# A change to a kernel

A Trainium2 kernel in raw Bass. Each change is traced through the code before it is run; then its result is given, and at the end why.

## The inputs

From the reference program:

~~~python
D_MODEL = 1024
BATCH = 1
SEQ = 256
DEPTH = 2
N_CONV_LAYERS = DEPTH // 2
N_MLA_LAYERS = DEPTH - N_CONV_LAYERS
CONV_WIDTH = 3
V_HEAD_DIM = 128
N_HEADS = D_MODEL // V_HEAD_DIM
QK_NOPE_DIM = 128
QK_ROPE_DIM = 64
KV_LORA_RANK = D_MODEL // 4
Q_LORA_RANK = 3 * D_MODEL // 8
D_FF = -(-8 * D_MODEL // (3 * 256)) * 256
ROPE_THETA = 10000.0
RMS_EPS = 1e-6
Q_BLOCK = 128
DEPTH_2 = 1
CHUNK = 64
LEFT_CHUNKS = 8
A_HEADS = 8
A_HEAD_DIM = 64
A_WIDTH = A_HEADS * A_HEAD_DIM
REL_CLIP = 128
B_HEADS = 4
B_HEAD_DIM = 128
B_WIDTH = B_HEADS * B_HEAD_DIM
CONV_K = 4
PEER_HEADS = 8
N_KEYS = 128
N_EXPERTS = N_KEYS * N_KEYS
PEER_TOPK = 16
D_KEY = 256
PEER_BLOCK = 128
EPS = 1e-6
IN_SIZES = [A_WIDTH, A_WIDTH, A_WIDTH, 2 * B_WIDTH, B_WIDTH, B_WIDTH, B_HEADS, B_HEADS, D_MODEL, D_MODEL]
IN_COLS = sum(IN_SIZES)
_drawn_inputs = setup_inputs
def setup_inputs(seed=0):
    out = dict(first_inputs(seed))
    for name, value in second_inputs(seed + 1).items():
        if name != "x":
            out[name + "_2"] = value
    return out
def setup_inputs(seed=0):
    import zlib
    import numpy as np
    out = dict(_drawn_inputs(seed))
    spreads = {}
    factors = {'conv_ffn_norm_g': 5.12,
     'kv_norm_g': 8.0,
     'kv_latent_norm_g': 8.0,
     'mla_norm_g': 8.0,
     'mla_q_norm_g': 8.0,
     'mla_ffn_norm_g': 5.635,
     'b_ada_2': 3.042,
     'norm1_g_2': 8.0,
     'conv_b_2': 200.0,
     'b_igate_2': 64.0,
     'rel_bias_2': 8.0,
     'mlstm_norm_g_2': 29.341,
     'norm2_g_2': 21.28,
     'final_g_2': 21.281}
    for name, (base, spread) in spreads.items():
        noise = np.random.default_rng([zlib.crc32(name.encode()), seed]).standard_normal(out[name].shape)
        drawn = base * np.exp(spread * noise) if base else spread * noise
        out[name] = __import__('jax').numpy.asarray(drawn.astype(out[name].dtype))
    for name, factor in factors.items():
        out[name] = (out[name] * factor).astype(out[name].dtype)
    return out
~~~

## The kernel

This version passes the check below. Parts that the changes do not touch are left out, as marked.

~~~python
from contextlib import ExitStack
import numpy as np
import concourse.bass as bass
from concourse import mybir
ALU = mybir.AluOpType
ACT = mybir.ActivationFunctionType
F32 = mybir.dt.float32
F32R = mybir.dt.float32r
U32 = mybir.dt.uint32
I32 = mybir.dt.int32
AX = mybir.AxisListType.X
P = 128
T = 256
TB = T // P
D = 1024
DC = D // P
# ... lines 17 to 23 left out
MLA_SCALE = float(NOPE + ROPE) ** -0.5
CW = 3
CK = 4
AH, AHD = 8, 64
# ... lines 28 to 35 left out
RING = 3
LEAD = 2
STAGES = [("conv_in", 3 * DC), ("conv_out", DC), ("ffn1", 3 * FT), ("latent", 7), ("uq", 6), ("ukv", 4),
          ("attn_out", DC), ("ffn2", 3 * FT), ("proj", 45), ("branch", DC), ("mix_out", DC),
          ("peer_q", 2 * PH), ("peer", 2 * NK)]
FIRST = {}
BLOCKS = 0
for _name, _count in STAGES:
    FIRST[_name] = BLOCKS
    BLOCKS += _count
MOD_BANK = (FIRST["ffn2"] + 2) % RING
# ... lines 47 to 52 stand in the diff
                      ("final", DC), ("norm1", DC), ("norm2", DC), ("final2", DC), ("mlstm", BH), ("c", DC),
                      ("b_ada", 6 * DC), ("conv_w", CW * DC), ("conv2_w", CK * 2 * BH), ("conv2_b", 2 * BH),
                      ("inv_freq", 1)]:
    GAIN[_name] = GAINS
    GAINS += _count
def block_no(const, trip=None, per_trip=1):
    return (const, trip, per_trip)
# ... lines 60 to 83 left out
def build(nc, stream, ada, gains, consts, positions, x_in, band_bias, gate_bias, sub_keys, out, put_off):
    with ExitStack() as ctx:
        place = [(nc.sbuf_base + 63) // 64 * 64]
        def sem(name):
            return ctx.enter_context(nc.semaphore(name))
# ... lines 89 to 101 left out
        xh = sb("xh", [P, DC, T], F32R)
        xl = sb("xl", [P, DC, T], F32R)
# ... lines 104 to 108 left out
        cols = sb("cols", [P, 4])
        csilu = sb("csilu", [P, DC])
        sd = sb("sd", [P, T])
        rs = sb("rs", [P, T])
# ... lines 113 to 142 left out
        cv = sb("cv", [P, 3, T])
        sg = sb("sg", [P, T])
        hid = sb("hid", [P, T])
# ... lines 146 to 180 left out
        bias = sb("bias", [P, AH, 3 * P])
# ... lines 182 to 199 left out
        wk = ctx.enter_context(nc.psum_tensor("wk", [P, 4, 512], F32))
# ... lines 201 to 206 left out
        block_used = sem("block_used")
# ... lines 208 to 212 left out
        summed = sem("summed")
        rooted = sem("rooted")
        scaled = sem("scaled")
        normed_hi = sem("normed_hi")
        normed = sem("normed")
        gate_copied = sem("gate_copied")
        gated = sem("gated")
        conved = sem("conved")
# ... lines 221 to 226 stand in the diff
        hid_lo = sem("hid_lo")
        lat_read = sem("lat_read")
        uq_read = sem("uq_read")
        ukv_read = sem("ukv_read")
        angles = sem("angles")
# ... lines 232 to 243 left out
        ada_added = sem("ada_added")
# ... lines 245 to 294 left out
        def const(name):
            a, b = CONST[name]
            return cst[:, a:b]
        def gain(name, k=0):
            return gv[:, GAIN[name] + k:GAIN[name] + k + 1]
# ... lines 300 to 306 stand in the diff
        def attention_base(kind):
            return 0 if kind == "latent" else HEADS
        block = ctx.enter_context(nc.Block())
        CONST_LOADS = 3
        @block.sync
        def _(sp):
# ... lines 313 to 328 left out
        def _(pool):
            pool.wait_ge(csilu_ready, 1)
            for n in range(6 * DC):
                part, k = divmod(n, DC)
                wait(pool, ada_added, n - 1)
                pool.dma_start(ada_w[:, n % 2], ada[k * P:(k + 1) * P, part * D:(part + 1) * D]).then_inc(ada_in[n % 2], 16)
            pool.wait_ge(mod_summed, 6)
            pool.dma_start(bias[:], band_bias).then_inc(band_in, 16)
# ... lines 337 to 351 left out
        def _(pe):
# ... lines 353 to 360 left out
            def features(blk, bank, ah, al, first_wait=None):
                ready(blk)
                for c in range(DC):
                    if first_wait is not None:
                        pe.wait_ge(normed, first_wait + c + 1)
                    mm = three(wk[:, bank, 0:T], piece(wh, blk, c * P, c * P + P), piece(wl, blk, c * P, c * P + P),
                               ah[:, c], al[:, c], c == 0, c == DC - 1)
                mm.then_inc(block_used, 1)
            def tokens(blk, bank, ah, al, n, first_wait=None):
                ready(blk)
                for c in range(DC):
                    if first_wait is not None:
                        pe.wait_ge(normed, first_wait + c + 1)
                    for b in range(TB):
                        mm = three(wk[:, bank, b * P:b * P + n], ah[:, c, b * P:(b + 1) * P], al[:, c, b * P:(b + 1) * P],
# ... lines 376 to 378 left out
            def norm_sum(name, c):
                if c == 0:
                    wait(pe, rooted, NORM_NO[name])
                pe.wait_ge(squares, squares_before(name) + c + 1)
                n = NORMS[NORM_NO[name]][1]
                mm = pe.matmul(wk[:, 3, 0:T], const("ones"), sq[:, c], start=c == 0, stop=c == n - 1)
                if c == n - 1:
                    mm.then_inc(summed, 1)
            def norm_sums(name, first=0):
                for c in range(first, NORMS[NORM_NO[name]][1]):
                    norm_sum(name, c)
            pe.wait_ge(const_in, 16 * CONST_LOADS)
            norm_sums("conv")
            def conv_tile(c, blk, first):
                wait(pe, gate_copied, c)
                features(blk, 0, xh, xl, normed_before("conv") if first else None)
                wait(pe, gated, c)
                features(after(blk, 1), 1, xh, xl)
                wait(pe, conved, c)
                features(after(blk, 2), 2, xh, xl)
# ... lines 399 to 401 left out
            def add_out(stage, ah, al, done, count, norm):
                for c in range(DC):
                    blk = block_no(FIRST[stage] + c)
                    if c == 0:
                        pe.wait_ge(done, count)
                    wait(pe, res_add, added[stage] + c - 2 if c >= RING else 0)
# ... lines 408 to 414 stand in the diff
                for j in range(part * DC, (part + 1) * DC):
                    mm = pe.matmul(wk[:, MOD_BANK, j:j + 1], ada_acc[:, part, (j % DC) * P:(j % DC + 1) * P],
                                   const("ones")[:, 0:1], start=True, stop=True)
                mm.then_inc(mod_summed, 1)
            def ffn(stage, norm, turn):
                first = FIRST[stage]
                base = turn * FT
                def w2(blk, j, start, stop):
                    ready(blk)
                    pe.wait_ge(hid_lo, base + j + 1)
                    for o in range(DC):
                        mm = three(acc_tile(o), piece(wh, blk, o * P, o * P + P), piece(wl, blk, o * P, o * P + P),
                                   hidh[:], hidl[:], start and o % 2 == 0, stop, skip=True)
# ... lines 428 to 438 stand in the diff
                with pe.Fori(2, FT) as j:
                    triple(j, block_no(first - 1, j), False)
                w2(block_no(first + 3 * FT - 1), FT - 1, False, True)
            ffn("ffn1", "ffn1", 0)
            norm_sums("mla")
            base = normed_before("mla")
            for k in range(7):
                blk = block_no(FIRST["latent"] + k)
                wait(pe, lat_read, k - 2)
                if k == 0:
                    features(blk, blk[0] % RING, xh, xl, base)
                elif k < 4:
                    features(blk, blk[0] % RING, xh, xl)
                elif k == 4:
                    features(blk, blk[0] % RING, yh, yl, base + DC)
                else:
                    features(blk, blk[0] % RING, yh, yl)
            norm_sums("qlat")
            pe.wait_ge(normed, normed_before("qlat") + QC)
            for k in range(6):
# ... lines 459 to 461 left out
                for t in range(2):
                    for c in range(QC):
                        at = (t * QC + c) * P
                        mm = three(wk[:, k % RING, t * T:(t + 1) * T], piece(wh, blk, at, at + P), piece(wl, blk, at, at + P),
                                   lath[:, KC + c], latl[:, KC + c], c == 0, c == QC - 1)
                mm.then_inc(block_used, 1)
                if k == 0:
                    norm_sums("kvlat")
            pe.wait_ge(normed, normed_before("kvlat") + KC)
            pe.wait_ge(uq_read, 6)
            for k in range(4):
# ... lines 473 to 476 left out
                if k < 2:
                    for t in range(4):
                        for c in range(KC):
                            at = c * 512 + t * P
                            mm = three(wk[:, b + t // 2, (t % 2) * T:(t % 2 + 1) * T], piece(wh, blk, at, at + P),
                                       piece(wl, blk, at, at + P), lath[:, c], latl[:, c], c == 0, c == KC - 1)
                else:
                    for t in range(TB):
                        for c in range(KC):
                            mm = three(wk[:, b + t], lath[:, c, t * P:(t + 1) * P], latl[:, c, t * P:(t + 1) * P],
# ... lines 487 to 489 left out
            def attention(kind, beside=None):
                h0 = attention_base(kind)
                def scores(i):
                    if kind == "band":
                        pe.wait_ge(masked, TB * (h0 + i))
                        r = AHD * (i % 2)
                        for b in range(TB):
                            mm = pe.matmul(wk[:, 3, b * P:b * P + (b + 1) * P], qa[r:r + AHD, i // 2, b * P:(b + 1) * P],
# ... lines 498 to 500 left out
                    for b in range(TB):
# ... lines 502 to 504 left out
                        bank = wk[:, unit % 3, 0:n]
# ... lines 506 to 511 left out
                def turn(i):
# ... lines 513 to 539 left out
                for i in range(HEADS):
                    if kind == "band":
                        beside(i, 0)
                    if i + 1 < HEADS:
                        scores(i + 1)
                    turn(i)
                    if kind == "band":
                        beside(i, 1)
                    if i >= 1:
                        mix(i - 1)
                mix(HEADS - 1)
            pe.wait_ge(ukv_read, 4)
            pe.wait_ge(trig, 3)
            attention("latent")
            add_out("attn_out", yh, yl, mixed_lo, HEADS, "ffn2")
            for part in range(4):
                mod_sums(part)
            ffn("ffn2", "ffn2", 1)
            norm_sums("final")
            for part in range(4, 6):
                mod_sums(part)
            norm_sums("mix")
            pe.wait_ge(mod_ready, 1)
            base = normed_before("mix")
            def proj(k):
                blk = block_no(FIRST["proj"] + k)
                bank = blk[0] % RING
                if k == 0:
                    tokens(blk, bank, xh, xl, 2 * BH, base)
                elif 9 <= k < 17:
# ... lines 570 to 575 left out
                    for b in range(TB):
                        for c in range(2):
                            mm = three(wk[:, b], xh[:, 2 * s + c, b * P:(b + 1) * P], xl[:, 2 * s + c, b * P:(b + 1) * P],
# ... lines 579 to 581 left out
                else:
# ... lines 583 to 588 left out
                    features(blk, bank, xh, xl)
# ... lines 590 to 637 left out
            for k in range(DC):
# ... lines 639 to 641 left out
                for s in range(2):
                    for c in range(4):
                        at = (4 * s + c) * P
                        mm = three(wk[:, 2 * (k % 2) + s, 0:T], piece(wh, blk, at, at + P), piece(wl, blk, at, at + P),
                                   yh[:, 4 * s + c], yl[:, 4 * s + c], c == 0, c == 3)
                mm.then_inc(block_used, 1)
            add_out("mix_out", xh, xl, branch_lo, DC, "peer")
            base = normed_before("peer")
            for k in range(2 * PH):
                blk = block_no(FIRST["peer_q"] + k)
                wait(pe, qp_ready, k - 2)
                features(blk, blk[0] % RING, xh, xl, base if k == 0 else None)
# ... lines 654 to 724 left out
            norm_sums("final2")
        @block.scalar
        def _(sc_e):
            def hi(blk):
# ... lines 729 to 731 left out
                nc.scalar.activation(wh[:, blk[0] % RING], raw[:, blk[0] % RING], ACT.Copy).then_inc(hi_ready, 1)
            def ahead(blk):
                if blk[1] is None and blk[0] + LEAD >= BLOCKS:
                    return
                hi(after(blk, LEAD))
            def used(blk):
                sc_e.wait_ge(block_used, number(blk) + 1)
            def square(name, c, src, src_sem=None, src_base=0):
                if c == 0:
                    wait(sc_e, normed, normed_before(name))
                if src_sem is not None:
                    sc_e.wait_ge(src_sem, src_base + c + 1)
                nc.scalar.activation(sq[:, c], src[:, c], ACT.Square).then_inc(squares, 1)
            def norm(name, src, src_sem=None, src_base=0, splits=(), first=0):
                n = NORMS[NORM_NO[name]][1]
                sc0 = scaled_before(name)
                nc.scalar.preload_act_table(ACT.Sqrt)
                for c in range(first, n):
                    square(name, c, src, src_sem, src_base)
                sc_e.wait_ge(summed, NORM_NO[name] + 1)
                nc.scalar.activation(sd[:], wk[:, 3, 0:T], ACT.Sqrt, bias=cols[:, 0:1], scale=1.0 / (n * P)
                                     ).then_inc(rooted, 1)
                for s, (dst, off, b) in enumerate(splits):
                    for c in range(n):
                        sc_e.wait_ge(scaled, sc0 + s * n + c + 1)
                        if b is None:
                            ins = nc.scalar.activation(dst[:, off + c], sq[:, c], ACT.Copy)
                        else:
                            ins = nc.scalar.activation(dst[:, off + c], sq[:, c], ACT.Identity,
                                                       bias=mod[:, b * DC + c:b * DC + c + 1])
                        ins.then_inc(normed_hi, 1)
# ... lines 763 to 768 left out
            for c in range(DC):
                sc_e.wait_ge(x_landed[c // 4], 16)
                square("conv", c, h)
            hi(block_no(1))
            norm("conv", h, splits=[(xh, 0, None)], first=DC)
            nc.scalar.activation(csilu[:], gv[:, GAIN["c"]:GAIN["c"] + DC], ACT.Silu).then_inc(csilu_ready, 1)
            sc_e.wait_ge(angles, 1)
            nc.scalar.activation(ang[:, 7], ang[:, 3], ACT.Sin).then_inc(trig, 1)
            nc.scalar.activation(ang[:, 6], ang[:, 4], ACT.Sin, bias=cols[:, 1:2], scale=-1.0).then_inc(trig, 1)
            def conv_tile(c, blk):
                ahead(blk)
                used(blk)
                wait(sc_e, gated, c)
                nc.scalar.activation(gc[:], wk[:, 0, 0:T], ACT.Copy).then_inc(gate_copied, 1)
                ahead(after(blk, 1))
                ahead(after(blk, 2))
                sc_e.wait_ge(conved, c + 1)
                dst = yh[:, c] if isinstance(c, int) else yh[:, bass.ds(c, 1)].rearrange("p a t -> p (a t)")
                nc.scalar.activation(dst, cv[:, 2], ACT.Copy).then_inc(conved_hi, 1)
# ... lines 788 to 820 stand in the diff
                    triple(j, block_no(first - 1, j))
# ... lines 822 to 828 stand in the diff
            norm("qlat", lat[:, KC:], lat_read, 4, splits=[(lath, KC, None)])
            for k in range(6):
                ahead(block_no(FIRST["uq"] + k))
                if k == 0:
                    norm("kvlat", lat, splits=[(lath, 0, None)])
            for k in range(4):
                ahead(block_no(FIRST["ukv"] + k))
            def attention(kind, beside=None):
                h0 = attention_base(kind)
                def exps(i):
                    for b in range(TB):
                        sc_e.wait_ge(masked, TB * (h0 + i) + b + 1)
                        wait(sc_e, turned, h0 + i)
                        nc.scalar.activation(pr[:, b, 0:(b + 1) * P], sc[:, b, 0:(b + 1) * P], ACT.Exp,
                                             bias=stat[:, 0, TB * i + b:TB * i + b + 1],
                                             accum_out=stat[:, 1, TB * i + b:TB * i + b + 1]).then_inc(expd, 1)
                def keep_hi(j):
                    if kind == "latent":
                        sc_e.wait_ge(mixed, j + 1)
                        nc.scalar.activation(yh[:, j], acc[:, 2 + j % 2, 0:T], ACT.Copy).then_inc(mixed_hi, 1)
                    elif j % 2 == 1:
                        sc_e.wait_ge(mixed, h0 + j + 1)
                        nc.scalar.activation(yh[:, j // 2], acc[:, 2 + (j // 2) % 2, 0:T], ACT.Copy).then_inc(mixed_hi, 1)
                exps(0)
                for i in range(HEADS):
                    if beside:
                        beside(i, 0)
# ... lines 856 to 858 left out
                    nc.scalar.activation(pt[:, n % 2], acc[:, n % 2, 0:3 * P], ACT.Copy).then_inc(pt_ready, 1)
                    if i + 1 < HEADS:
                        exps(i + 1)
                    if beside:
                        beside(i, 1)
                    if i >= 1:
                        keep_hi(i - 1)
# ... lines 866 to 872 stand in the diff
                blk = block_no(FIRST["proj"] + k)
                ahead(blk)
                if 2 <= k < 10:
                    sc_e.wait_ge(conv2, k - 1)
                    nc.scalar.activation(qk[:, k - 2], uc[:, CK - 1], ACT.Silu).then_inc(silu2, 1)
                if k < 12 or k in (13, 14, 15):
                    return
                used(blk)
                src = wk[:, blk[0] % RING, 0:T]
                if k in (12, 16):
                    dst = vb[:].rearrange("p b h d -> p b (h d)") if k == 12 else va[:].rearrange("p b h d -> p b (h d)")
                    nc.scalar.activation(dst, wk[:, 0:2], ACT.Copy).then_inc(proj_act, 1)
                elif k < 25:
                    dst = qa[:, k - 17] if k < 21 else ka[:, k - 21]
                    nc.scalar.activation(dst, src, ACT.Copy).then_inc(proj_act, 1)
                else:
                    dst = ob[:, k - 25] if k < 29 else (ga if k < 37 else gb)[:, (k - 29) % DC]
                    nc.scalar.activation(dst, src, ACT.Tanh, scale=0.5).then_inc(proj_act, 1)
                    sc_e.wait_ge(proj_act, k - 14)
                    nc.scalar.activation(dst, dst, ACT.Copy, scale=0.5, bias=0.5).then_inc(sigmoids, 1)
# ... lines 893 to 895 left out
            nc.scalar.activation(gw[:, :, 1], gw[:, :, 0], ACT.Exp, scale=-1.0).then_inc(gate_exp, 1)
            sc_e.wait_ge(gate_exp, 1)
            nc.scalar.activation(gw[:, :, 2], gw[:, :, 1], ACT.Ln, bias=cols[:, 3:4]).then_inc(gate_exp, 1)
            proj(11)
            proj(12)
            def m_exps(unit):
                n = (unit % TB + 1) * P
                sc_e.wait_ge(decay_max, unit + 1)
                nc.scalar.activation(dm[:, 1:n + 1], dm[:, 1:n + 1], ACT.Exp, bias=ms[:, 0, unit:unit + 1]
# ... lines 905 to 907 left out
            for unit in range(TB * BH):
# ... lines 909 to 913 left out
                nc.scalar.activation(st[:, 0:n], acc[:, 2, 0:n], ACT.Copy).then_inc(st_ready, 1)
# ... lines 915 to 921 left out
            nc.scalar.activation(ms[:, 5], ms[:, 4], ACT.Sqrt, bias=cols[:, 0:1], scale=1.0 / BD).then_inc(m_root, 1)
            proj(29)
            for i in range(BH):
                sc_e.wait_ge(m_gated, i + 1)
                nc.scalar.activation(yh[:, 4 + i], uc[:, i % 2], ACT.Copy).then_inc(m_hi, 1)
            attention("band", lambda i, half: proj(30 + 2 * i + half) if 30 + 2 * i + half < 45 else None)
            for k in range(DC):
                ahead(block_no(FIRST["branch"] + k))
                sc_e.wait_ge(branch_sum, k + 1)
                nc.scalar.activation(xh[:, k], uc[:, 2], ACT.Copy).then_inc(branch_hi, 1)
            add_out("mix_out", "peer")
            norm("peer", h, res_add, 4 * DC, splits=[(xh, 0, 3)], first=DC - 1)
            for k in range(2 * PH):
                blk = block_no(FIRST["peer_q"] + k)
                ahead(blk)
                used(blk)
                nc.scalar.activation(qp[:, k], wk[:, blk[0] % RING, 0:T], ACT.Copy).then_inc(qp_ready, 1)
            for n in range(4 * TB):
                b, g = divmod(n, 4)
                sc_e.wait_ge(key_scored, n + 1)
                nc.scalar.activation(ks[:, b, 4 * g:4 * g + 4], acc[:, g].rearrange("p (s k) -> p s k", s=4), ACT.Copy
                                     ).then_inc(key_read, 1)
            p0 = FIRST["peer"]
            def activate(blk, i, k):
                used(blk)
                nc.scalar.activation(acts[:, k], wk[:, k, 0:T], ACT.Gelu_apprx_tanh).then_inc(act_ready, 1)
            def gate_group(g, par):
                sc_e.wait_ge(hot_used, g + 1)
                tok = gates[:, bass.ds(g * 4, 4)].rearrange("p t k -> p (t k)")
                nc.scalar.activation(tok, acc[:, 2 + par], ACT.Copy).then_inc(gates_kept, 1)
# ... lines 952 to 972 left out
            for b in range(TB):
                sc_e.wait_ge(keys_turned, b + 1)
                nc.scalar.activation(i_t[:, :, b * P:(b + 1) * P],
                                     acc[:, b, 0:3 * P].rearrange("p (s t) -> p s t", s=3), ACT.Copy
# ... lines 977 to 986 left out
            def weights_hi(j, k, blk):
# ... lines 988 to 990 left out
                nc.scalar.activation(ph[:, k], w32[:], ACT.Copy).then_inc(w_hi, 1)
# ... lines 992 to 1007 left out
        def _(dve):
            v = nc.vector
            done = [0]
            def chain(ins):
                done[0] += 1
                ins.then_inc(step, 1)
                dve.wait_ge(step, done[0])
            def lo(blk):
                s = blk[0] % RING
                dve.wait_ge(hi_ready, number(blk) + 1)
                v.tensor_tensor(wl[:, s], raw[:, s], wh[:, s].bitcast(F32), ALU.subtract).then_inc(lo_ready, 1)
            def ahead(blk):
                if blk[1] is None and blk[0] + LEAD >= BLOCKS:
                    return
                lo(after(blk, LEAD))
            def used(blk):
                dve.wait_ge(block_used, number(blk) + 1)
            def norm(name, src, splits=(), dst=None):
                n = NORMS[NORM_NO[name]][1]
                sc0, hi0 = scaled_before(name), normed_before(name)
                dve.wait_ge(rooted, NORM_NO[name] + 1)
                wait(dve, scaled, sc0)
                wait(dve, normed, hi0)
                chain(v.reciprocal(rs[:], sd[:]))
                def scale(g, c, to):
                    v.scalar_tensor_tensor(out=to, in0=src[:, c], scalar=g(c), in1=rs[:], op0=ALU.mult,
                                           op1=ALU.mult).then_inc(scaled, 1)
                if dst is not None:
                    for c in range(n):
                        scale(dst[0], c, dst[1][:, c])
                    return
                for s, (g, th, tl, off, shift) in enumerate(splits):
                    def rest(c):
                        dve.wait_ge(normed_hi, hi0 + s * n + c + 1)
                        a, b = sq[:, c], th[:, off + c].bitcast(F32)
                        if shift is None:
                            ins = v.tensor_tensor(tl[:, off + c], a, b, ALU.subtract)
                        else:
                            ins = v.scalar_tensor_tensor(out=tl[:, off + c], in0=a, in1=b, op0=ALU.add, op1=ALU.subtract,
                                                         scalar=mod[:, shift * DC + c:shift * DC + c + 1])
                        ins.then_inc(normed, 1)
                    for c in range(n):
                        if s > 0:
                            dve.wait_ge(normed, hi0 + (s - 1) * n + c + 1)
                        scale(g, c, sq[:, c])
                        if c >= 1:
                            rest(c - 1)
                    rest(n - 1)
            def gain_of(name):
                return lambda c: gain(name, c)
            def columns(t, base=0):
                return lambda c: t[:, base + c:base + c + 1]
            v.memset(cols[:, 0:1], EPS).then_inc(set_up, 1)
            v.memset(cols[:, 1:2], float(np.pi / 2)).then_inc(set_up, 1)
            v.memset(cols[:, 2:3], 0.0).then_inc(set_up, 1)
            v.memset(cols[:, 3:4], 1.0).then_inc(set_up, 1)
# ... lines 1064 to 1068 left out
            norm("conv", h, splits=[(gain_of("conv"), xh, xl, 0, None)])
            chain(v.tensor_copy(ang[:, 0], pos_i[:]))
            chain(v.tensor_scalar(ang[:, 1], ang[:, 0], gain("inv_freq"), None, ALU.mult))
            chain(v.tensor_scalar(ang[:, 2], ang[:, 1], float(1 / (2 * np.pi)), ROUND, ALU.mult, ALU.add))
            chain(v.tensor_scalar(ang[:, 2], ang[:, 2], -ROUND, None, ALU.add))
            for k, part in enumerate(TWO_PI_PARTS):
                chain(v.scalar_tensor_tensor(out=ang[:, 1], in0=ang[:, 2], scalar=-part, in1=ang[:, 1],
# ... lines 1076 to 1079 left out
            def conv_tile(c, blk):
# ... lines 1081 to 1085 left out
                base = c * (CW + 1)
                ahead(blk)
                used(after(blk, 1))
# ... lines 1089 to 1091 left out
                v.tensor_tensor(z[:, CW - 1:], gc[:], wk[:, 1, 0:T], ALU.mult).then_inc(gated, 1)
                ahead(after(blk, 1))
                dve.wait_ge(gated, c + 1)
                v.tensor_scalar(cv[:, 0], z[:, 0:T], at(taps, 0, CW), None, ALU.mult).then_inc(conv_step, 1)
                dve.wait_ge(conv_step, c * CW + 1)
                v.scalar_tensor_tensor(out=cv[:, 1], in0=z[:, 1:T + 1], scalar=at(taps, 1, CW), in1=cv[:, 0],
                                       op0=ALU.mult, op1=ALU.add).then_inc(conv_step, 1)
                dve.wait_ge(conv_step, c * CW + 2)
                v.scalar_tensor_tensor(out=cv[:, 0], in0=z[:, 2:T + 2], scalar=at(taps, 2, CW), in1=cv[:, 1],
# ... lines 1101 to 1103 left out
                used(after(blk, 2))
                v.tensor_tensor(cv[:, 2], cv[:, 0], wk[:, 2, 0:T], ALU.mult).then_inc(conved, 1)
# ... lines 1106 to 1108 left out
                v.tensor_tensor(tile(yl), cv[:, 2], tile(yh).bitcast(F32), ALU.subtract).then_inc(conved_lo, 1)
# ... lines 1110 to 1112 left out
            def ada_piece(n):
                part, k = divmod(n, DC)
                dve.wait_ge(ada_in[n % 2], (n // 2 + 1) * 16)
                if k == 0:
                    v.tensor_scalar(ada_acc[:, part], ada_w[:, n % 2], csilu[:, k:k + 1], None, ALU.mult
                                    ).then_inc(ada_added, 1)
                else:
# ... lines 1120 to 1126 stand in the diff
                    if beside:
                        beside(c)
                    used(blk)
                    src = wk[:, blk[0] % RING, 0:T]
                    if factor is None:
                        ins = v.tensor_tensor(h[:, c], h[:, c], src, ALU.add)
                    else:
# ... lines 1134 to 1159 stand in the diff
                for j in range(1, FT):
                    triple(j, block_no(first + 3 * j - 1))
                    if j <= len(pieces_of):
                        ada_piece(pieces_of[j - 1])
                last = block_no(first + 3 * FT - 1)
                rest(FT - 1)
                ahead(last)
                used(last)
                for c in range(DC):
                    v.tensor_tensor(h[:, c], h[:, c], acc_tile(c), ALU.add).then_inc(res_add, 1)
            dve.wait_ge(csilu_ready, 1)
            ffn("ffn1", "ffn1", 0, range(0, 21))
            norm("mla", h, splits=[(gain_of("kv"), xh, xl, 0, None), (gain_of("mla"), yh, yl, 0, None)])
            dve.wait_ge(trig, 2)
            for k in range(7):
                blk = block_no(FIRST["latent"] + k)
                ahead(blk)
                used(blk)
                b = blk[0] % RING
                if k < 2:
                    v.tensor_copy(lat[:, k], wk[:, b, 0:T]).then_inc(lat_read, 1)
                elif k == 3:
                    x1, x2 = wk[:, (b - 1) % RING, 0:T], wk[:, b, 0:T]
# ... lines 1183 to 1188 left out
                    v.tensor_tensor(kpe[:, 0], rt[:, 1, 0:T], rt[:, 0, 0:T], ALU.subtract).then_inc(lat_read, 1)
                    v.tensor_tensor(kpe[:, 1], rt[:, 1, T:2 * T], rt[:, 0, T:2 * T], ALU.add).then_inc(lat_read, 1)
                elif k > 3:
                    v.tensor_copy(lat[:, KC + k - 4], wk[:, b, 0:T]).then_inc(lat_read, 1)
            norm("qlat", lat[:, KC:], splits=[(gain_of("qlat"), lath, latl, KC, None)])
            for k in range(6):
                blk = block_no(FIRST["uq"] + k)
                ahead(blk)
                if k == 0:
                    norm("kvlat", lat, splits=[(gain_of("kvlat"), lath, latl, 0, None)])
                used(blk)
                b = k % RING
                if k < 4:
                    v.tensor_copy(qn[:, 2 * k:2 * k + 2], wk[:, b].rearrange("p (a t) -> p a t", a=2)).then_inc(uq_read, 1)
                elif k == 5:
                    x1 = wk[:, (b - 1) % RING].rearrange("p (a t) -> p a t", a=2)
                    x2 = wk[:, b].rearrange("p (a t) -> p a t", a=2)
                    dve.wait_ge(lat_read, 7)
                    for s in range(2):
# ... lines 1208 to 1213 left out
                        v.tensor_tensor(qpe[:, 0, s], rt[:, 1, 0:T], rt[:, 0, 0:T], ALU.subtract).then_inc(step, 1)
# ... lines 1215 to 1218 left out
            for k in range(4):
                blk = block_no(FIRST["ukv"] + k)
                ahead(blk)
                used(blk)
                b = 2 * (k % 2)
                if k < 2:
                    v.tensor_copy(kn[:, 4 * k:4 * k + 4].rearrange("p a t -> p (a t)"),
                                  wk[:, b:b + 2].rearrange("p a t -> p (a t)")).then_inc(ukv_read, 1)
                else:
                    a = 4 * (k - 2)
                    v.tensor_copy(vm[:, :, a:a + 4].rearrange("p b a d -> p b (a d)"), wk[:, b:b + 2]).then_inc(ukv_read, 1)
            v.engine_nop().then_inc(trig, 1)
            def attention(kind, beside=None):
                h0 = attention_base(kind)
                def mask(i, b):
# ... lines 1234 to 1237 left out
                    if kind == "latent":
                        m, scale, src = const("mask")[:, b * P:b * P + n], MLA_SCALE, wk[:, unit % 3, 0:n]
                    else:
                        m, scale, src = bias[:, i, b * P:b * P + n], AHD ** -0.5, wk[:, 3, b * P:b * P + n]
                    chain(v.scalar_tensor_tensor(out=sc[:, b, 0:n], in0=src, scalar=scale, in1=m,
# ... lines 1243 to 1245 left out
                def divide(i, b):
# ... lines 1247 to 1249 left out
                    chain(v.reciprocal(stat[:, 2, s:s + 1], stat[:, 1, s:s + 1]))
# ... lines 1251 to 1257 left out
                for i in range(HEADS + 1):
                    if beside and i < HEADS:
                        beside(i, 0)
                    if i + 1 < HEADS:
                        softmax(i + 1)
                    if beside and i < HEADS:
                        beside(i, 1)
                    if i >= 1:
                        j = i - 1
                        if kind == "latent":
                            dve.wait_ge(mixed_hi, j + 1)
                            v.tensor_tensor(yl[:, j], acc[:, 2 + j % 2, 0:T], yh[:, j].bitcast(F32), ALU.subtract
                                            ).then_inc(mixed_lo, 1)
                        elif j % 2 == 1:
                            dve.wait_ge(mixed_hi, HEADS + j // 2 + 1)
                            v.tensor_tensor(yl[:, j // 2], acc[:, 2 + (j // 2) % 2, 0:T], yh[:, j // 2].bitcast(F32),
                                            ALU.subtract).then_inc(mixed_lo, 1)
            def piece_of_head(i, half):
                if half == 1:
                    ada_piece(21 + i)
            attention("latent", piece_of_head)
# ... lines 1279 to 1285 stand in the diff
            chain(v.tensor_tensor(mod[:], wk[:, MOD_BANK, 0:6 * DC], gv[:, GAIN["b_ada"]:GAIN["b_ada"] + 6 * DC], ALU.add))
            for s, name in enumerate(["norm1", "norm2"]):
                part = mod[:, (3 * s + 1) * DC:(3 * s + 2) * DC]
                chain(v.scalar_tensor_tensor(out=modg[:, s], in0=part, scalar=1.0,
                                             in1=gv[:, GAIN[name]:GAIN[name] + DC], op0=ALU.add, op1=ALU.mult))
            v.engine_nop().then_inc(mod_ready, 1)
            chain(v.memset(u[:, 0:CK - 1], 0.0))
            norm("mix", h, splits=[(columns(modg[:, 0]), xh, xl, 0, 0)])
            def proj(k):
                blk = block_no(FIRST["proj"] + k)
                ahead(blk)
                if k == 0:
                    dve.wait_ge(band_in, 48)
                    used(blk)
                    for b in range(TB):
                        ins = v.tensor_tensor(gt[:, b], wk[:, blk[0] % RING, b * P:b * P + 2 * BH], gbias[:], ALU.add)
# ... lines 1302 to 1305 left out
                elif k < 9:
                    used(blk)
# ... lines 1308 to 1310 left out
                    v.tensor_copy(u[:, CK - 1:], wk[:, blk[0] % RING, 0:T]).then_inc(proj_dve, 1)
                    dve.wait_ge(proj_dve, k + 1)
                    chain(v.tensor_scalar(uc[:, 0], u[:, 0:T], gv[:, w0:w0 + 1], gain("conv2_b", c), ALU.mult, ALU.add))
# ... lines 1314 to 1329 left out
            for b in range(TB):
                chain(v.scalar_tensor_tensor(out=gt[:, b, BH:], in0=gt[:, b, BH:], scalar=0.0, in1=gw[:, b, 2],
                                             op0=ALU.min, op1=ALU.subtract))
# ... lines 1333 to 1345 left out
            def m_weigh(unit):
# ... lines 1347 to 1360 left out
                chain(v.reciprocal(col(6), col(3)))
# ... lines 1362 to 1377 left out
            chain(v.reciprocal(ms[:, 7], ms[:, 5]))
# ... lines 1379 to 1385 left out
            for i in range(BH):
# ... lines 1387 to 1392 left out
                v.tensor_tensor(yl[:, 4 + i], uc[:, i % 2], yh[:, 4 + i].bitcast(F32), ALU.subtract).then_inc(m_lo, 1)
            attention("band", lambda i, half: proj(30 + 2 * i + half) if 30 + 2 * i + half < 45 else None)
            dve.wait_ge(sigmoids, 20)
            for k in range(DC):
# ... lines 1397 to 1400 left out
                v.tensor_tensor(uc[:, 0], ga[:, k], wk[:, b, 0:T], ALU.mult).then_inc(step, 1)
# ... lines 1402 to 1406 left out
                v.tensor_tensor(xl[:, k], uc[:, 2], xh[:, k].bitcast(F32), ALU.subtract).then_inc(branch_lo, 1)
# ... lines 1408 to 1433 left out
            for b in range(TB):
# ... lines 1435 to 1450 left out
                v.tensor_tensor(best[:, b], best[:, b], soft[:, b, 0].unsqueeze(2).to_broadcast([P, PH, TOPK]),
                                ALU.subtract).then_inc(best_sub, 1)
# ... lines 1453 to 1514 left out
            def rest(j, k):
                dve.wait_ge(w_hi, j + 1)
                v.tensor_tensor(pl[:, k], w32[:], ph[:, k].bitcast(F32), ALU.subtract).then_inc(w_lo, 1)
# ... lines 1518 to 1533 left out
            for c in range(DC):
                v.scalar_tensor_tensor(out=h[:, c], in0=acc_tile(c), scalar=mod[:, 5 * DC + c:5 * DC + c + 1], in1=h[:, c],
                                       op0=ALU.mult, op1=ALU.add).then_inc(res_add, 1)
# ... lines 1537 to 1542 left out
def kernel(x, positions, conv_norm_g, conv_w_in, conv_w, conv_w_out, conv_ffn_norm_g, conv_ffn_w13, conv_ffn_w2,
# ... lines 1544 to 1554 left out
    def ffn(w13, w2):
        gu = pieces(f(w13)[0]).reshape(2, FT, P, 1024)
        o = f(w2)[0].reshape(FT, P, D)
        order = [gu[0, 0], gu[1, 0]]
        for j in range(1, FT):
            order += [gu[0, j], gu[1, j], o[j - 1]]
        return np.stack(order + [o[FT - 1]])
# ... lines 1562 to 1627 left out
~~~

## The check

Each version is built for the chip and then run in the instruction-level simulator with its race detector on. The run must end, and the outputs must be finite and agree with the reference within bounds. A version can fail by a data race, a semaphore race, a deadlock, NaN or inf, wrong values, a read of memory that it has not written, or a refusal by the build. The simulator fills memory that was never written with NaN and refuses most reads of bytes that still belong to an earlier tile.

## Change 1, to the kernel above

~~~diff
--- before.py
+++ after.py
@@ -47,6 +47,7 @@
 NORMS = [("conv", DC, 1), ("ffn1", DC, 1), ("mla", DC, 2), ("qlat", QC, 1), ("kvlat", KC, 1), ("ffn2", DC, 1),
          ("final", DC, 0), ("mix", DC, 1), ("peer", DC, 1), ("final2", DC, 0)]
 NORM_NO = {n: i for i, (n, _, _) in enumerate(NORMS)}
+LATE = ["ffn1", "ffn2"]
 GAIN = {}
 GAINS = 0
 for _name, _count in [("conv", DC), ("ffn1", DC), ("kv", DC), ("mla", DC), ("kvlat", KC), ("qlat", QC), ("ffn2", DC),
@@ -221,6 +222,8 @@
         conved_hi = sem("conved_hi")
         conved_lo = sem("conved_lo")
         res_add = sem("res_add")
+        gate_scaled = sem("gate_scaled")
+        up_scaled = sem("up_scaled")
         silu_ready = sem("silu_ready")
         hid_ready = sem("hid_ready")
         hid_hi = sem("hid_hi")
@@ -300,7 +303,7 @@
         def squares_before(name):
             return sum(n for _, n, _ in NORMS[:NORM_NO[name]])
         def scaled_before(name):
-            return sum(n * max(k, 1) for _, n, k in NORMS[:NORM_NO[name]])
+            return sum(n * max(k, 1) for m, n, k in NORMS[:NORM_NO[name]] if m not in LATE)
         def normed_before(name):
             return sum(n * k for _, n, k in NORMS[:NORM_NO[name]])
         added = {name: i * DC for i, name in enumerate(["conv_out", "ffn1", "attn_out", "ffn2", "mix_out", "peer"])}
@@ -408,7 +411,8 @@
                     features(blk, blk[0] % RING, ah, al)
                     if c >= 2:
                         norm_sum(norm, c - 2)
-                norm_sums(norm, DC - 2)
+                if norm not in LATE:
+                    norm_sums(norm, DC - 2)
             add_out("conv_out", yh, yl, conved_lo, DC, "ffn1")
             def mod_sums(part):
                 pe.wait_ge(ada_added, (part + 1) * DC)
@@ -428,11 +432,12 @@
                     mm.then_inc(block_used, 1)
                 b0 = first % RING
                 features(block_no(first), b0, xh, xl, normed_before(norm))
+                norm_sums(norm, DC - 2)
                 features(block_no(first + 1), (b0 + 1) % RING, xh, xl)
                 def triple(j, blk, start):
-                    pe.wait_ge(silu_ready, base + j)
+                    pe.wait_ge(gate_scaled, base + j)
                     features(blk, b0, xh, xl)
-                    pe.wait_ge(hid_ready, base + j)
+                    pe.wait_ge(up_scaled, base + j)
                     features(after(blk, 1), (b0 + 1) % RING, xh, xl)
                     w2(after(blk, 2), j - 1, start, False)
                 triple(1, block_no(first + 2), True)
@@ -788,33 +793,47 @@
             conv_tile(0, block_no(0))
             with sc_e.Fori(1, DC) as c:
                 conv_tile(c, block_no(0, c))
+            def late_split(name, c, base):
+                sc_e.wait_ge(res_add, base + c + 1)
+                nc.scalar.activation(xh[:, c], h[:, c], ACT.Copy, scale=gain(name, c)).then_inc(normed_hi, 1)
+                square(name, c, h, res_add, base)
+            def late_root(name):
+                sc_e.wait_ge(summed, NORM_NO[name] + 1)
+                nc.scalar.activation(sd[:], wk[:, 3, 0:T], ACT.Sqrt, bias=cols[:, 0:1], scale=1.0 / (DC * P)
+                                     ).then_inc(rooted, 1)
             def add_out(stage, norm_name):
                 for c in range(DC):
                     ahead(block_no(FIRST[stage] + c))
                     if c >= 1:
-                        square(norm_name, c - 1, h, res_add, added[stage])
+                        if norm_name in LATE:
+                            late_split(norm_name, c - 1, added[stage])
+                        else:
+                            square(norm_name, c - 1, h, res_add, added[stage])
+                if norm_name in LATE:
+                    late_split(norm_name, DC - 1, added[stage])
             add_out("conv_out", "ffn1")
-            def ffn(stage, norm_name, turn, res):
+            def ffn(stage, norm_name, turn):
                 first = FIRST[stage]
                 base = turn * FT
-                b0 = first % RING
-                norm(norm_name, h, res_add, res, splits=[(xh, 0, None)], first=DC - 1)
-                def silu(blk, j):
-                    used(blk)
+                ahead(block_no(first))
+                nc.scalar.preload_act_table(ACT.Sqrt)
+                late_root(norm_name)
+                nc.scalar.preload_act_table(ACT.Silu)
+                def silu(j):
+                    sc_e.wait_ge(gate_scaled, base + j + 1)
                     wait(sc_e, hid_ready, base + j)
-                    nc.scalar.activation(sg[:], wk[:, b0, 0:T], ACT.Silu).then_inc(silu_ready, 1)
+                    nc.scalar.activation(sg[:], cv[:, 0], ACT.Silu).then_inc(silu_ready, 1)
                 def split_hid(j, used_before):
                     sc_e.wait_ge(hid_ready, base + j + 1)
                     sc_e.wait_ge(block_used, used_before)
                     nc.scalar.activation(hidh[:], hid[:], ACT.Copy).then_inc(hid_hi, 1)
-                ahead(block_no(first))
-                silu(block_no(first), 0)
                 ahead(block_no(first + 1))
+                silu(0)
                 def triple(j, blk):
                     ahead(blk)
                     split_hid(j - 1, number(blk))
-                    silu(blk, j)
                     ahead(after(blk, 1))
+                    silu(j)
                     ahead(after(blk, 2))
                 triple(1, block_no(first + 2))
                 with sc_e.Fori(2, FT) as j:
@@ -822,7 +841,7 @@
                 last = block_no(first + 3 * FT - 1)
                 split_hid(FT - 1, number(last))
                 ahead(last)
-            ffn("ffn1", "ffn1", 0, 0)
+            ffn("ffn1", "ffn1", 0)
             norm("mla", h, res_add, DC, splits=[(xh, 0, None), (yh, 0, None)])
             for k in range(7):
                 ahead(block_no(FIRST["latent"] + k))
@@ -866,7 +885,7 @@
                 keep_hi(HEADS - 1)
             attention("latent")
             add_out("attn_out", "ffn2")
-            ffn("ffn2", "ffn2", 1, 2 * DC)
+            ffn("ffn2", "ffn2", 1)
             norm("final", h, res_add, 3 * DC)
             norm("mix", h, scaled, scaled_before("final"), splits=[(xh, 0, 0)])
             def proj(k):
@@ -1120,7 +1139,11 @@
                     dve.wait_ge(ada_added, n)
                     v.scalar_tensor_tensor(out=ada_acc[:, part], in0=ada_w[:, n % 2], scalar=csilu[:, k:k + 1],
                                            in1=ada_acc[:, part], op0=ALU.mult, op1=ALU.add).then_inc(ada_added, 1)
-            def add_out(stage, factor=None, beside=None):
+            def late_rest(name, c):
+                dve.wait_ge(normed_hi, normed_before(name) + c + 1)
+                v.scalar_tensor_tensor(out=xl[:, c], in0=h[:, c], scalar=gain(name, c), in1=xh[:, c].bitcast(F32),
+                                       op0=ALU.mult, op1=ALU.subtract).then_inc(normed, 1)
+            def add_out(stage, factor=None, beside=None, late=None):
                 for c in range(DC):
                     blk = block_no(FIRST[stage] + c)
                     ahead(blk)
@@ -1134,26 +1157,38 @@
                         ins = v.scalar_tensor_tensor(out=h[:, c], in0=src, scalar=factor(c), in1=h[:, c], op0=ALU.mult,
                                                      op1=ALU.add)
                     ins.then_inc(res_add, 1)
-            add_out("conv_out")
+                    if late and c >= 1:
+                        late_rest(late, c - 1)
+                if late:
+                    late_rest(late, DC - 1)
+            add_out("conv_out", late="ffn1")
             def ffn(stage, norm_name, turn, pieces_of):
                 first = FIRST[stage]
                 base = turn * FT
                 b0 = first % RING
-                norm(norm_name, h, splits=[(gain_of(norm_name), xh, xl, 0, None)])
+                ahead(block_no(first))
+                dve.wait_ge(rooted, NORM_NO[norm_name] + 1)
+                chain(v.reciprocal(rs[:], sd[:]))
+                def scale_gate(blk, j):
+                    used(blk)
+                    v.tensor_tensor(cv[:, 0], rs[:], wk[:, b0, 0:T], ALU.mult).then_inc(gate_scaled, 1)
                 def product(blk, j):
                     used(blk)
+                    v.tensor_tensor(cv[:, 1], rs[:], wk[:, (b0 + 1) % RING, 0:T], ALU.mult).then_inc(up_scaled, 1)
+                    dve.wait_ge(up_scaled, base + j + 1)
                     dve.wait_ge(silu_ready, base + j + 1)
                     wait(dve, hid_lo, base + j)
-                    v.tensor_tensor(hid[:], sg[:], wk[:, (b0 + 1) % RING, 0:T], ALU.mult).then_inc(hid_ready, 1)
+                    v.tensor_tensor(hid[:], sg[:], cv[:, 1], ALU.mult).then_inc(hid_ready, 1)
                 def rest(j):
                     dve.wait_ge(hid_hi, base + j + 1)
                     v.tensor_tensor(hidl[:], hid[:], hidh[:].bitcast(F32), ALU.subtract).then_inc(hid_lo, 1)
-                ahead(block_no(first))
+                scale_gate(block_no(first), 0)
                 ahead(block_no(first + 1))
                 product(block_no(first + 1), 0)
                 def triple(j, blk):
                     ahead(blk)
                     rest(j - 1)
+                    scale_gate(blk, j)
                     ahead(after(blk, 1))
                     product(after(blk, 1), j)
                     ahead(after(blk, 2))
@@ -1279,7 +1314,7 @@
             def piece_of_block(c):
                 if c in (1, 3, 5):
                     ada_piece(29 + c // 2)
-            add_out("attn_out", beside=piece_of_block)
+            add_out("attn_out", beside=piece_of_block, late="ffn2")
             ffn("ffn2", "ffn2", 1, range(32, 6 * DC))
             norm("final", h, dst=(gain_of("final"), h))
             dve.wait_ge(mod_summed, 6)
~~~

### Trace

1. Hunks in order.
- `LATE = ["ffn1", "ffn2"]`; new semaphores `gate_scaled`, `up_scaled`.
- `scaled_before` skips the LATE norms.
- PE `add_out` drops the last two `norm_sum` calls for LATE; PE `ffn` issues them (wk bank 3) after the first `features`; `triple` waits on `gate_scaled`/`up_scaled` instead of `silu_ready`/`hid_ready`.
- ACT: `late_split` writes `xh[:, c]` from `h` with a gain pointer scale, then `square`; `late_root` writes `sd`; `silu` reads `cv[:, 0]`; `norm` is removed from `ffn`.
- DVE: `late_rest` writes `xl`; `ffn` takes the reciprocal into `rs`; `scale_gate` writes `cv[:, 0]`, `product` writes `cv[:, 1]`; `norm` is removed.

2. Counts, with DC=8, QC=3, KC=2, FT=11.
- `normed_before`: ffn1 8, mla 16, qlat 32, kvlat 35, ffn2 37. `late_split` and `late_rest` each add 8 to `normed_hi`/`normed`, so these bases hold.
- `scaled`: conv 8, mla 16, qlat 3, kvlat 2. `scaled_before("mla")`=8 and `scaled_before("final")`=29, matching the increments that remain.
- `squares`: `late_split` runs for c=0..6 in the loop and c=7 after it, 8 in all. `summed` and `rooted` still rise once per norm.
- `gate_scaled`/`up_scaled`: j=0 plus j=1..10 gives 11 per turn, equal to `base = turn * FT`.

The counts agree.

3. Do the new waits form a cycle? PE `features(first)` needs `normed` 9..16 and `ready(first)`.
- DVE `late_rest(c)` needs `normed_hi` 8+c+1. ACT gives it after `res_add` c+1, which DVE issued earlier.
- `ahead(blk)` prepares blk+2, so `first` and `first+1` were prepared in `add_out` at c=6 and c=7.
- PE then runs `norm_sums(norm, 6)`, which needs `squares` 15 and 16, already issued, and raises `summed`.
- ACT `ahead(first)` prepares first+2; the wait in `hi` is left out. Then `late_root` raises `rooted`, DVE takes the reciprocal, and `scale_gate(0)` raises `gate_scaled`=1.
- ACT `ahead(first+1)` now precedes `silu(0)`. With RING=3 its slot is that of `first`, already used.
- In `triple(j)`, `ahead(after(blk,1))` takes blk's slot. PE `features(blk)` needs only `ready(blk)` and `gate_scaled` base+j, both from the previous trip.
- DVE `rest(j-1)` needs `hid_hi`. `split_hid` waits for `block_used >= number(blk)`, blocks that PE finishes before blk.

No cycle appears in the printed lines.

4. `xh` overwrite by `late_split`. The earlier readers in the conv stage are the PE `features` on xh and DVE `rest` in norm "conv". `res_add` c+1 follows `used(blk)` of conv_out block c, and the skill's TensorE page states that matmuls complete in program order. Those matmuls had waited on `normed`, so DVE's reads are covered too. For ffn2, the latent blocks waited on `normed` up to 24 and beyond, and the same chain orders both `xh` and `xl`.

5. `h` and `xl` in `late_rest`. DVE reads `h[:, c]`, which it wrote itself. The chain `res_add` → ACT → `normed_hi` → `dve.wait_ge(normed_hi, ...)` orders that read. The next write of `h`, at the end of `ffn`, follows `used(last)`, which follows PE's waits on `normed` and `squares`. Operands are two SBUF tensors and an SBUF pointer scalar, all from partition 0, which is legal.

6. `sq`, `sd`, bank 3.
- `square` at c=0 waits `normed >= normed_before(name)`, 8 or 37, which closes the previous norm's reads of `sq`.
- `late_root` writes `sd` after the previous reciprocal, since ACT waited on `scaled` in that norm.
- For the following norm "mla", ACT has waited `gate_scaled`, which comes after the chained reciprocal.
- PE `norm_sum` at c=0 waits `rooted`. The next write to bank 3 is again behind `rooted`, or, for "final", `wait(pe, rooted, 6)`.

Nothing here is left unordered.

7. `rs`. The removed `norm` carried `wait(dve, scaled, sc0)` and `wait(dve, normed, hi0)` before the reciprocal. Are the conv-norm reads of `rs` still ordered? ACT waited `scaled` 8 in norm "conv", before `late_root`, and DVE waits `rooted`, so they are ordered transitively. For norm "mla", the last reads of `rs` are `scale_gate(10)` and the `cv[:, 1]` write. DVE waits `up_scaled` 11 itself and `silu_ready` 11, which implies `gate_scaled` 11. Both are closed.

8. `cv[:, 0]`. `scale_gate(j)` overwrites what `silu(j-1)` read; `product(j-1)` waited `silu_ready >= base+j` earlier on DVE. The first write follows `used(first)`, after PE waited `conved_lo`, which closes the conv tile's use of `cv`. `silu(j)` reads after `gate_scaled >= base+j+1`, and `sg` is kept by `wait(sc_e, hid_ready, base + j)`.

9. `cv[:, 1]`. `product(j)` writes it, waits `up_scaled`, then reads it, so the read-after-write is closed. Its previous reader is `hid` of trip j-1 on the same engine. Between them `rest(j-1)` waits `hid_hi >= base+j`, and `split_hid(j-1)` raised that after `hid_ready >= base+j`. At j=0 of turn 1, `rest(10)` of turn 0 does the same. The overwrite is ordered.

10. PSUM banks. FIRST: conv_out 24, ffn1 32 (b0=2, up bank 0), latent 65, uq 72, ukv 78, attn_out 82, ffn2 90 (b0=0, up bank 1), MOD_BANK=92%3=2.
- PE rewrites b0 after `gate_scaled` base+j and the up bank after `up_scaled` base+j. DVE is now the sole reader of both, one instruction each.
- ffn1 entry: bank 2 was last written by block 29 (c=5) and bank 0 by block 30 (c=6). `features(first)` waits `normed` 9 at its first matmul, which implies only `res_add` 2. Is block 29's read finished? `norm_sum(norm, 5)` at c=7 waited `squares` 14, which follows `res_add` 6, so bank 2 is free. Bank 0 follows `norm_sums(norm, 6)`, which implies `res_add` 8.
- ffn2 entry: bank 0 belongs to block 87 (c=5) and is closed the same way; bank 1 belongs to block 88.
- `mod_sums(0)` writes bank 2 directly after `add_out("attn_out")`. Bank 2 is block 89's (c=7): 89%3=2.

11. That last point, followed through. In the passing code `norm_sums(norm, DC - 2)` stood before `mod_sums` and waited `squares` for c=7, hence `res_add` 24, DVE's read of block 89. It is now skipped for "ffn2".
- `mod_sums(0)` waits only `ada_added >= 8`, met during ffn1, where pieces 0..9 are issued (j=1..10). So PE writes `wk[:, 2, 0:8]` straight after block 89's matmuls, while DVE reads `wk[:, 2, 0:T]` after `used(89)`.
- Does the piece schedule change this? `ada_piece` numbers 21 onward assume 21 earlier pieces, so FT=11 conflicts with `range(0, 21)`. D_FF=2816 gives 22 tiles of 128, so FT=22, correcting steps 2, 7 and 10.
- With FT=22: latent 98, uq 105, ukv 111, attn_out 115, ffn2 123. Every index shifts by 33, the banks are unchanged, and c=7 is block 122, with 122%3=2=MOD_BANK. The counts remain `base = turn * FT`.
- Parts 0..2 need `ada_added` 8, 16, 24, reached by the latent attention. Part 3 needs 32, from `piece_of_block` c=5, issued before the c=7 read. None of these orders the matmuls after DVE's read of bank 2.
- The matmuls write columns 0..31 with `start=True`, the same bytes that DVE adds into `h[:, 7]`.

The pair is unordered on every schedule.

12. Weighing. Steps 2 to 9 close, and ffn1 has no `mod_sums` before it, so the run should reach attn_out. There the PE writes of `mod_sums` to wk bank 2 and DVE's read of block 122 have lost their only ordering wait. The race detector should report this before the wrong values in `h[:, 7]` and `mod` reach the comparison. The forecast is a data race.

Verdict before the run: it fails with a data race (chance of passing: 4 in 100).

### Result

The version failed with a data race.

~~~text
PsumBankConflict: PSUM bank conflict (core 0): DVE READ(wk) and the earlier PE WRITE(wk) both use PSUM bank 2, partitions 0-31, and nothing orders them: the earlier instruction is PE instruction #3024 and engine DVE is only synchronized with PE instructions through #3014.
Prior Instruction I-1782 :  PE Matmult wait:S[ada_added]>=16 out=[dt.float32@wk_set+1032:[[2048, 128], [1, 1]]] in=[dt.float32@cst_58_set+256:[[1282, 128], [1, 1]], dt.float32@ada_acc_73_set+1024:[[6144, 128], [1, 128]]] start_tensor_calc=True stop_tensor_calc=True tile_size=(128, 128) tile_position=(0, 0) 
Current Instruction I-7780 : DVE TensorTensor wait:S[block_used]>=123 out=[dt.float32@h_49_set+1792:[[2048, 128], [1, 256]]] in=[dt.float32@h_49_set+1792:[[2048, 128], [1, 256]], dt.float32@wk_set+1024:[[2048, 128], [1, 256]]] op=AluOpType.add  update:S[res_add]++1
~~~

## Trying a fix

Step 11 found this fault. `DVE READ(wk)` is I-7780, the add into `h[:, 7]` behind `block_used>=123`; I-1782 is `mod_sums(1)`'s first matmul behind `ada_added>=16`, writing bank 2, column 8. PE must wait for `res_add` 24 before `mod_sums`.

~~~diff
--- before.py
+++ after.py
@@ -558,4 +558,5 @@
             attention("latent")
             add_out("attn_out", yh, yl, mixed_lo, HEADS, "ffn2")
+            pe.wait_ge(res_add, added["attn_out"] + DC)
             for part in range(4):
                 mod_sums(part)
~~~

`added["attn_out"] + DC` is 24, and the eighth DVE add of attn_out raises `res_add` to it on finishing its read of bank 2, so all four `mod_sums` parts follow. That add needs only block 122 and the earlier pieces, none of which needs `mod_sums`, so no cycle appears. Parts 4 and 5 meet no other user of bank 2 in ffn2. A hidden second fault or a precision bound in the unnormalised split remains the risk. Chance of passing: 88 in 100.

The patched version passed the check.

The pass confirms that the added `res_add` wait gives PE the missing order; the patched version was not run on a chip. It cures the fault, with no hunk of the change undone. It gives up an overlap: ffn2's first `features` follow the wait too, although their early pieces need fewer `normed` counts; moving the four parts behind the relocated `norm_sums` should also do, since its wait for `squares` 37 implies `res_add` 24.

"needs only block 122 and the earlier pieces": DVE's `ahead` and `late_rest` waits also precede that add. None needs `mod_sums`. That ffn2 has "no other user of bank 2" rests partly on `acc_tile`, left out.

## Why change 1 failed

In the passing kernel `norm_sums(norm, DC - 2)` ended `add_out`; its wait for `squares` 37 implied DVE's read, and `if norm not in LATE` took it away.

The rule is in the Trainium skill, PSUM — Partial Sum Buffer: two engines on one bank and quadrant need a semaphore between them. On a chip (not run) an overlap raises `PSUM_COLLISION`, and if PE is first, DVE adds the modulation sums into `h[:, 7]`.

The trace in hindsight. Step 11 decided it, by asking what the skipped `norm_sums` had ordered. The message confirms its block and bank.

False, corrected in step 11: "FT=11" (step 2) is 22; `scale_gate(10)` and counts of 11 (step 7) are 21 and 22; "block 89's" (step 10) is 122, blocks 87 and 88 there are 120 and 121, and its FIRST values from latent on are 33 too low; the 11 increments per turn of step 2 are 22. Left uncorrected: "`rest(10)` of turn 0" (step 9) is `rest(21)`; "pieces 0..9" (step 11) is 0..20; "straight after block 89's matmuls" (step 11) passes over `norm_sum(norm, 5)`, which stands between and whose wait for `squares` 35 gives only `res_add` 22. Step 12's wrong values in `mod` are unsupported: the `mod_sums` matmuls follow block 122 in PE's order and DVE only reads the bank, so of the two only `h[:, 7]` is at risk.

FT was inferred, its definition being left out. Step 3 rested on the left-out wait in `hi`; the patched version ran to the end in the simulator.

To carry over. When a change moves an engine's instructions that carry a wait to a later point, list every instruction now issued before that wait, including those of an untouched caller.
